# Per-head key normalisation in the RWKV element stage, moved from token-major sums and transposes to block-ones matmuls in feature-major layout

A Trainium2 kernel in Tile, reviewed for correctness before it was run.

## The reference

~~~python
import jax
import jax.numpy as jnp
from jax import lax
import numpy as np
D_MODEL = 2048
BATCH = 1
SEQ = 256
DEPTH = 1
RWKV_WIDTH = 1024
RWKV_HEAD_DIM = 64
RWKV_HEADS = RWKV_WIDTH // RWKV_HEAD_DIM
DECAY_LORA = 64
ICLR_LORA = 64
GN_EPS = 64e-5
MOBA_WIDTH = 1024
MOBA_HEAD_DIM = 64
MOBA_HEADS = MOBA_WIDTH // MOBA_HEAD_DIM
MOBA_BLOCK = 256
MOBA_TOPK = 3
QUERY_CHUNK = 16
RMS_EPS = 1e-6
NEG_INF = -1e30
IN_SPLITS = (RWKV_WIDTH, RWKV_WIDTH, RWKV_WIDTH, RWKV_WIDTH, DECAY_LORA, ICLR_LORA,
             MOBA_WIDTH, MOBA_WIDTH, MOBA_WIDTH, MOBA_WIDTH, D_MODEL, D_MODEL)
IN_COLS = 4 * RWKV_WIDTH + DECAY_LORA + ICLR_LORA + 4 * MOBA_WIDTH + 2 * D_MODEL
kernel_name = "hybrid_rwkv7_moba_gated_block"
def rms_norm(x, g):
    xf = x.astype(jnp.float32)
    xf = xf * lax.rsqrt(jnp.mean(xf * xf, axis=-1, keepdims=True) + RMS_EPS)
    return (xf * g.astype(jnp.float32)).astype(x.dtype)
def token_shift(p, mu):
    prev = jnp.pad(p, ((0, 0), (1, 0), (0, 0)))[:, :-1]
    return p + (prev - p) * mu
def rwkv7_mix(p_r, p_k, p_v, p_wd, p_ad, mu_r, mu_k, mu_v, mu_w, mu_a, w0, w_decay_up,
              a0, w_iclr_up, k_k, k_a, r_k, gn_w, gn_b):
    B, S, _ = p_r.shape
    H, N = RWKV_HEADS, RWKV_HEAD_DIM
    f32 = jnp.float32
    r = token_shift(p_r, mu_r)
    k = token_shift(p_k, mu_k)
    v = token_shift(p_v, mu_v)
    xw = token_shift(p_wd, mu_w)
    xa = token_shift(p_ad, mu_a)
    w = -jax.nn.softplus(-(w0 + jnp.tanh(xw) @ w_decay_up)) - 0.5
    decay = jnp.exp(-jnp.exp(w.astype(f32)))
    a = jax.nn.sigmoid(a0 + xa @ w_iclr_up)
    kk = (k * k_k).reshape(B, S, H, N).astype(f32)
    kk = kk / jnp.maximum(jnp.sqrt(jnp.sum(kk * kk, axis=-1, keepdims=True)), 1e-12)
    k = k * (1.0 + (a - 1.0) * k_a)
    def heads(t):
        return t.reshape(B, S, H, N).astype(f32)
    rh, kh, vh, wh, ah = heads(r), heads(k), heads(v), heads(decay), heads(a)
    bh = kk * ah
    xs = tuple(jnp.moveaxis(t, 1, 0) for t in (rh, wh, kh, vh, kk, bh))
    def step(state, inp):
        r_t, w_t, k_t, v_t, kk_t, b_t = inp
        sa = jnp.einsum('bhvk,bhk->bhv', state, -kk_t)
        state = (state * w_t[:, :, None, :]
                 + sa[..., None] * b_t[:, :, None, :]
                 + v_t[..., None] * k_t[:, :, None, :])
        y_t = jnp.einsum('bhvk,bhk->bhv', state, r_t)
        return state, y_t
    state0 = jnp.zeros((B, H, N, N), f32)
    _, y = lax.scan(step, state0, xs)
    y = jnp.moveaxis(y, 0, 1)
    mean = jnp.mean(y, axis=-1, keepdims=True)
    var = jnp.mean(jnp.square(y - mean), axis=-1, keepdims=True)
    y = ((y - mean) * lax.rsqrt(var + GN_EPS)).reshape(B, S, H * N)
    y = y * gn_w.astype(f32) + gn_b.astype(f32)
    bonus = jnp.sum(rh * kh * r_k.reshape(H, N).astype(f32), axis=-1, keepdims=True) * vh
    y = y + bonus.reshape(B, S, H * N)
    return y.astype(p_r.dtype)
def moba_attention(p_q, p_k, p_v, q_norm_w, k_norm_w):
    B, S, _ = p_q.shape
    H, Dh, BLK, C = MOBA_HEADS, MOBA_HEAD_DIM, MOBA_BLOCK, QUERY_CHUNK
    nb = -(-S // BLK)
    s_pad = nb * BLK
    n_sel = min(MOBA_TOPK, nb)
    scale = Dh ** -0.5
    q = rms_norm(p_q.reshape(B, S, H, Dh), q_norm_w).transpose(0, 2, 1, 3)
    k = rms_norm(p_k.reshape(B, S, H, Dh), k_norm_w).transpose(0, 2, 1, 3)
    v = p_v.reshape(B, S, H, Dh).transpose(0, 2, 1, 3)
    pad = ((0, 0), (0, 0), (0, s_pad - S), (0, 0))
    kb = jnp.pad(k, pad).reshape(B, H, nb, BLK, Dh)
    vb = jnp.pad(v, pad).reshape(B, H, nb, BLK, Dh)
    k_mean = jnp.mean(kb, axis=3)
    q_blk = jnp.arange(S) // BLK
    gate = jnp.einsum('bhsd,bhnd->bhsn', q, k_mean).astype(jnp.float32)
    past = jnp.arange(nb)[None, :] < q_blk[:, None]
    gate = jnp.where(past, gate, NEG_INF)
    _, sel = lax.top_k(gate, n_sel)
    sel_valid = jnp.arange(n_sel)[None, :] < q_blk[:, None]
    b_ix = jnp.arange(B)[:, None, None, None]
    h_ix = jnp.arange(H)[None, :, None, None]
    key_off = jnp.arange(BLK)
    def chunk(c):
        t0 = c * C
        blk = t0 // BLK
        q_c = lax.dynamic_slice_in_dim(q, t0, C, axis=2)
        sel_c = lax.dynamic_slice_in_dim(sel, t0, C, axis=2)
        valid_c = lax.dynamic_slice_in_dim(sel_valid, t0, C, axis=0)
        k_own = lax.dynamic_index_in_dim(kb, blk, axis=2, keepdims=False)
        v_own = lax.dynamic_index_in_dim(vb, blk, axis=2, keepdims=False)
        s_own = jnp.einsum('bhcd,bhjd->bhcj', q_c, k_own).astype(jnp.float32) * scale
        q_pos = t0 + jnp.arange(C)
        k_pos = blk * BLK + key_off
        s_own = jnp.where(k_pos[None, :] <= q_pos[:, None], s_own, NEG_INF)
        k_g = kb[b_ix, h_ix, sel_c]
        v_g = vb[b_ix, h_ix, sel_c]
        s_g = jnp.einsum('bhcd,bhckjd->bhckj', q_c, k_g).astype(jnp.float32) * scale
        s_g = jnp.where(valid_c[:, :, None], s_g, NEG_INF)
        logits = jnp.concatenate([s_own, s_g.reshape(B, H, C, n_sel * BLK)], axis=-1)
        probs = jax.nn.softmax(logits, axis=-1).astype(v.dtype)
        p_own = probs[..., :BLK]
        p_g = probs[..., BLK:].reshape(B, H, C, n_sel, BLK)
        return (jnp.einsum('bhcj,bhjd->bhcd', p_own, v_own)
                + jnp.einsum('bhckj,bhckjd->bhcd', p_g, v_g))
    o = lax.map(chunk, jnp.arange(S // C))
    return o.transpose(1, 0, 3, 2, 4).reshape(B, S, H * Dh)
def setup_inputs(seed: int = 0) -> dict:
    key = jax.random.key(seed)
    ks = jax.random.split(key, 24)
    f32 = jnp.float32
    L = DEPTH
    def nrm(k, shape, scale):
        return jax.random.normal(k, shape, f32) * scale
    n = jnp.arange(RWKV_WIDTH, dtype=f32) / (RWKV_WIDTH - 1)
    decay_speed = -7.0 + 5.0 * n ** 0.85
    return {
        "x": nrm(ks[0], (BATCH, SEQ, D_MODEL), 1.0),
        "norm_w": 1.0 + nrm(ks[1], (L, D_MODEL), 0.02),
        "w_in": nrm(ks[2], (L, D_MODEL, IN_COLS), D_MODEL ** -0.5),
        "mu_r": jax.random.uniform(ks[3], (L, RWKV_WIDTH), f32, 0.1, 0.9),
        "mu_k": jax.random.uniform(ks[4], (L, RWKV_WIDTH), f32, 0.1, 0.9),
        "mu_v": jax.random.uniform(ks[5], (L, RWKV_WIDTH), f32, 0.1, 0.9),
        "mu_w": jax.random.uniform(ks[6], (L, DECAY_LORA), f32, 0.1, 0.9),
        "mu_a": jax.random.uniform(ks[7], (L, ICLR_LORA), f32, 0.1, 0.9),
        "w0": decay_speed[None, :] + 0.5 + nrm(ks[8], (L, RWKV_WIDTH), 0.05),
        "w_decay_up": nrm(ks[9], (L, DECAY_LORA, RWKV_WIDTH), 0.5 * DECAY_LORA ** -0.5),
        "a0": nrm(ks[10], (L, RWKV_WIDTH), 0.1),
        "w_iclr_up": nrm(ks[11], (L, ICLR_LORA, RWKV_WIDTH), 0.5 * ICLR_LORA ** -0.5),
        "k_k": 0.85 + nrm(ks[12], (L, RWKV_WIDTH), 0.02),
        "k_a": 1.0 + nrm(ks[13], (L, RWKV_WIDTH), 0.02),
        "r_k": nrm(ks[14], (L, RWKV_WIDTH), 0.1),
        "gn_w": 1.0 + nrm(ks[15], (L, RWKV_WIDTH), 0.02),
        "gn_b": nrm(ks[16], (L, RWKV_WIDTH), 0.02),
        "q_norm_w": 1.0 + nrm(ks[17], (L, MOBA_HEAD_DIM), 0.02),
        "k_norm_w": 1.0 + nrm(ks[18], (L, MOBA_HEAD_DIM), 0.02),
        "w_proj_rwkv": nrm(ks[19], (L, RWKV_WIDTH, D_MODEL), RWKV_WIDTH ** -0.5),
        "w_proj_moba": nrm(ks[20], (L, MOBA_WIDTH, D_MODEL), MOBA_WIDTH ** -0.5),
        "w_out": nrm(ks[21], (L, D_MODEL, D_MODEL), D_MODEL ** -0.5),
    }
def reference(x, norm_w, w_in, mu_r, mu_k, mu_v, mu_w, mu_a, w0, w_decay_up, a0, w_iclr_up,
              k_k, k_a, r_k, gn_w, gn_b, q_norm_w, k_norm_w, w_proj_rwkv, w_proj_moba, w_out):
    split_at = [int(i) for i in np.cumsum(IN_SPLITS)[:-1]]
    B, S, _ = x.shape
    for layer in range(DEPTH):
        h = rms_norm(x, norm_w[layer])
        p = h @ w_in[layer]
        (p_r, p_k, p_v, z_a, p_wd, p_ad,
         p_q, p_kq, p_vq, z_b, g_a, g_b) = jnp.split(p, split_at, axis=-1)
        y_a = rwkv7_mix(p_r, p_k, p_v, p_wd, p_ad, mu_r[layer], mu_k[layer], mu_v[layer],
                        mu_w[layer], mu_a[layer], w0[layer], w_decay_up[layer], a0[layer],
                        w_iclr_up[layer], k_k[layer], k_a[layer], r_k[layer], gn_w[layer],
                        gn_b[layer])
        y_a = y_a * jax.nn.silu(z_a)
        y_b = moba_attention(p_q, p_kq, p_vq, q_norm_w[layer], k_norm_w[layer])
        y_b = y_b * jax.nn.silu(z_b)
        merged = (jax.nn.sigmoid(g_a) * (y_a @ w_proj_rwkv[layer])
                  + jax.nn.sigmoid(g_b) * (y_b @ w_proj_moba[layer]))
        x = x + merged @ w_out[layer]
    return x
_first_inputs = setup_inputs
def setup_inputs(seed=0):
    import zlib
    import numpy as np
    out = dict(_first_inputs(seed))
    spreads = {}
    factors = {'norm_w': 3.978,
     'mu_w': 41.811,
     'w_decay_up': 5.671,
     'a0': 4.204,
     'k_k': 64.0,
     'k_a': 7.824,
     'gn_w': 64.0,
     'gn_b': 64.0,
     'q_norm_w': 64.0,
     'k_norm_w': 64.0}
    for name, (base, spread) in spreads.items():
        noise = np.random.default_rng([zlib.crc32(name.encode()), seed]).standard_normal(out[name].shape)
        drawn = base * np.exp(spread * noise) if base else spread * noise
        out[name] = jnp.asarray(drawn.astype(out[name].dtype))
    for name, factor in factors.items():
        out[name] = (out[name] * factor).astype(out[name].dtype)
    return out
_narrow_inputs = setup_inputs
def setup_inputs(seed=0):
    out = dict(_narrow_inputs(seed))
    wider = {'k_k': 12.0, 'gn_w': 5.46, 'gn_b': 5.42, 'q_norm_w': 8.49, 'k_norm_w': 8.8}
    for name, times in wider.items():
        mean = out[name].mean()
        out[name] = (mean + times * (out[name] - mean)).astype(out[name].dtype)
    return out
_drawn_inputs = setup_inputs
def setup_inputs(seed=0):
    import zlib
    import numpy as np
    out = dict(_drawn_inputs(seed))
    spreads = {}
    factors = {}
    for name, (base, spread) in spreads.items():
        noise = np.random.default_rng([zlib.crc32(name.encode()), seed]).standard_normal(out[name].shape)
        drawn = base * np.exp(spread * noise) if base else spread * noise
        out[name] = jnp.asarray(drawn.astype(out[name].dtype))
    for name, factor in factors.items():
        out[name] = (out[name] * factor).astype(out[name].dtype)
    return out
~~~

## The kernel before

This version passed the check below.

Parts that the change does not touch are left out, as marked.

~~~python
import math
from contextlib import ExitStack
import concourse.bass as bass
import concourse.tile as tile
from concourse import mybir
from concourse.masks import make_identity
from concourse._compat import with_exitstack
F32 = mybir.dt.float32
F32R = mybir.dt.float32r
BF16 = mybir.dt.bfloat16
U8 = mybir.dt.uint8
AF = mybir.ActivationFunctionType
ALU = mybir.AluOpType
AX = mybir.AxisListType
P = 128
D = 2048
S = 256
KT = D // P
IN_COLS = 12416
GN_EPS = 64e-5
RMS_EPS = 1e-6
LAM = math.exp(-0.5)
C_R, C_K, C_V, C_ZA, C_WD = 0, 1024, 2048, 3072, 4096
C_Q, C_KQ, C_VQ, C_ZB = 4224, 5248, 6272, 7296
C_GA, C_GB = 8320, 10368
PV_NORM, PV_MUR, PV_MUK, PV_MUV, PV_W0, PV_A0 = 0, 16, 24, 32, 40, 48
PV_KK, PV_KA, PV_RK, PV_GW, PV_GB = 56, 64, 72, 80, 88
PV_MUWA, PV_QN, PV_KN, PV_N = 96, 97, 98, 99
@with_exitstack
def tile_hybrid_block(ctx: ExitStack, tc: tile.TileContext, x, pv, wdu, wau,
                      w_in, w_pr, w_pm, w_out, out):
    nc = tc.nc
    act, dve, pool, pe, sp = nc.scalar, nc.vector, nc.gpsimd, nc.tensor, nc.sync
    cp = ctx.enter_context(tc.tile_pool(name="cp", bufs=1))
    wp = ctx.enter_context(tc.tile_pool(name="wp", bufs=2))
    sb = ctx.enter_context(tc.tile_pool(name="sb", bufs=1))
    dp = ctx.enter_context(tc.tile_pool(name="dp", bufs=1, space=bass.MemoryType.DRAM))
    pm = ctx.enter_context(tc.tile_pool(name="pm", bufs=4, space=bass.MemoryType.PSUM))
    psd = ctx.enter_context(tc.tile_pool(name="psd", bufs=4, space=bass.MemoryType.PSUM))
    cnt = [0]
    def nm(s):
        cnt[0] += 1
        return f"{s}_{cnt[0]}"
    def T(tag, shape, dt=F32, bufs=1):
        return sb.tile(shape, dt, tag=tag, name=nm(tag), bufs=bufs)
    def PSM():
        return pm.tile([P, 512], F32, tag="pm", name=nm("pm"))
    def PSS():
        return psd.tile([P, 512], F32, tag="ps", name=nm("ps"))
    def C(name, shape, dt=F32):
        return cp.tile(shape, dt, tag=name, name=name)
    def f32(ap):
        return ap.bitcast(F32)
    xs = [[T(t, [P, 1024]) for t in row] for row in (("k", "cs"), ("a", "kk"))]
    def load_x(c0, c1):
        for t in range(2):
            sp.dma_start(xs[t][c0 // 1024][:, c0 % 1024:(c1 - 1) % 1024 + 1],
                         x[t * P:(t + 1) * P, c0:c1])
    load_x(0, 512)
    epsr = C("epsr", [P, 1])
    pool.memset(epsr, RMS_EPS)
    ident = C("ident", [P, P])
    make_identity(nc, ident)
    PV = C("pv", [P, PV_N])
    pool.dma_start(PV, pv)
    warm = C("warm", [P, 1])
    act.activation(warm, epsr, AF.Sqrt)
    epsg = C("epsg", [P, 1])
    pool.memset(epsg, GN_EPS)
    m2 = C("m2", [P, 2, 64], U8)
    mq = C("mq", [P, 2, P], U8)
    mtmp = T("LL1", [P, 3, P])
    mone = T("sg", [P, P])
    pool.memset(mone, 1.0)
    for i, (step, op) in enumerate(((1, ALU.is_gt), (1, ALU.is_ge), (-1, ALU.is_ge))):
        pool.affine_select(mtmp[:, i, :], mone, pattern=[[step, P]], compare_op=op, fill=0.0, base=0,
                           channel_multiplier=-step)
    for i in range(2):
        for p in range(2):
            sl = slice(64 * p, 64 * p + 64)
            dve.tensor_copy(m2[sl, i, :], mtmp[sl, i, sl])
    dve.tensor_copy(mq[:, 1, :], mtmp[:, 2, :])
    dve.tensor_copy(mq[:, 0, :], mone)
    bones = C("bones", [P, P], F32R)
    pool.memset(mone, 0.0)
    pool.memset(mone[0:64, 0:64], 1.0)
    pool.memset(mone[64:128, 64:128], 1.0)
    dve.tensor_copy(bones, mone)
    sel2 = C("sel2", [P, 2])
    pool.memset(sel2, 0.0)
    pool.memset(sel2[0:64, 0:1], 1.0)
    pool.memset(sel2[64:128, 1:2], 1.0)
    rst = C("rst", [P, 16, 65], BF16)
    pool.memset(rst, 1.0)
    pool.memset(rst[:, :, 0:1], 0.0)
    omu = C("omu", [P, 25])
    dve.tensor_scalar(omu[:, 0:24], PV[:, PV_MUR:PV_MUR + 24], -1.0, 1.0, ALU.mult, ALU.add)
    dve.tensor_scalar(omu[:, 24:25], PV[:, PV_MUWA:PV_MUWA + 1], -1.0, 1.0, ALU.mult, ALU.add)
    LL = [T(f"LL{p}", [P, 4, 4, 2, 64]) for p in range(2)]
    X64 = T("X64", [P, 16, 64])
    for ap in (LL[0], LL[1], X64):
        pool.memset(ap, 0.0)
    xh = C("xh", [P, KT, S], F32R)
    xl = C("xl", [P, KT, S], F32R)
    ssx = C("ssx", [P, 2, 2])
    rsx = C("rsx", [P, 2])
    rbc = C("rbc", [P, S])
    turned = {}
    def turn_x(*js):
        for j in js:
            turned[j] = pt = PSS()
            for t in range(2):
                for i in range(2):
                    k = 2 * j + i
                    pe.transpose(pt[:, i * S + t * P:i * S + (t + 1) * P],
                                 xs[t][k // 8][:, (k % 8) * P:(k % 8 + 1) * P], ident)
    def scale_hi(j, i):
        k = 2 * j + i
        act.activation(xh[:, k, :], turned[j][:, i * S:(i + 1) * S], AF.Identity,
                       scale=PV[:, PV_NORM + k:PV_NORM + k + 1])
    def scale_lo(j, i):
        k = 2 * j + i
        dve.scalar_tensor_tensor(xl[:, k, :], turned[j][:, i * S:(i + 1) * S],
                                 PV[:, PV_NORM + k:PV_NORM + k + 1], f32(xh[:, k, :]),
                                 ALU.mult, ALU.subtract)
    sqd = T("ep", [P, 1024])
    def square_x(t, hf):
        act.activation(sqd, xs[t][hf], AF.Square, accum_out=ssx[:, t, hf:hf + 1])
    def rms_x():
        dve.tensor_reduce(rsx, ssx, AX.X, ALU.add)
        act.activation(rsx, rsx, AF.Sqrt, bias=epsr, scale=1.0 / D)
        dve.reciprocal(rsx, rsx)
        pt = PSS()
        for t in range(2):
            pe.transpose(pt[:, t * P:(t + 1) * P], rsx[:, t:t + 1].to_broadcast([P, P]), ident)
        dve.tensor_copy(rbc, pt[:, 0:S])
    rbc2 = rbc.rearrange("p (o t) -> p o t", o=1).to_broadcast([P, 2, S])
    def normed(o, ps):
        dve.tensor_tensor(o.rearrange("p (f t) -> p f t", f=2), ps.rearrange("p (f t) -> p f t", f=2),
                          rbc2, ALU.mult)
    queue = []
    urgent = []
    done = set()
    def add_side(gen, mark=None):
        queue.append((gen, mark))
    def step(q):
        while q:
            gen, mark = q[0]
            try:
                next(gen)
                return
            except StopIteration:
# ... lines 153 to 161 left out
    def pump():
        step_urgent()
        step(queue)
    def drain(mark=None):
        while (queue or urgent) and (mark is None or mark not in done):
            step_urgent()
            step(queue)
    jobs = []
    def split_hi(job, i=None):
        if not i:
            job["hi"] = wp.tile([P, 1024], F32R, tag="hi", name=nm("hi"), bufs=3)
            job["src"] = job["raw"][:, job["hf"] * 1024:(job["hf"] + 1) * 1024]
        c = slice(0, 1024) if i is None else slice(512 * i, 512 * i + 512)
        act.activation(job["hi"][:, c], job["src"][:, c], AF.Copy)
    def split_lo(job, i=None):
        if not i:
            job["lo"] = wp.tile([P, 1024], F32R, tag="lo", name=nm("lo"), bufs=3)
        c = slice(0, 1024) if i is None else slice(512 * i, 512 * i + 512)
        dve.tensor_tensor(job["lo"][:, c], job["src"][:, c], f32(job["hi"][:, c]), ALU.subtract)
    loads = []
    def emit_load(j):
        wsrc, r0, nk, c0, w = loads[j]["spec"]
        raw = wp.tile([P, 2048], F32, tag="raw", name=nm("raw"), bufs=2)
# ... lines 185 to 192 left out
        if j < 2:
            load_x(*((512, 1024), (1024, 1536))[j])
    def chunk(wsrc, c0, w, kts, mm, post, pre=None, acc=None):
        nk = 2048 // w
        st = {}
# ... lines 198 to 205 left out
    def run_jobs(look):
# ... lines 207 to 232 left out
        def run(i):
# ... lines 234 to 239 left out
            pump()
        wt = PSS()
        with tc.manual_schedule(engines=ordered):
            for _ in range(8):
                pe.transpose(wt[:, 0:P], ident, ident)
            for j, i, turns, sqs in ((None, 0, (0, 1), ()), (None, 1, (), ()), (0, 2, (2, 3), ()),
                                     (1, 3, (), ((0, 0), (1, 0))), (2, 4, (4, 5), ((0, 1), (1, 1))),
                                     (3, 5, (6, 7), ())):
                if j is not None:
                    run(j)
                turn_x(*turns)
# ... lines 251 to 260 left out
    def mm_fm(mh, ml):
        def f(jb):
# ... lines 263 to 270 left out
            for i, fi, passes in order:
# ... lines 272 to 274 left out
                for ps in passes:
                    pe.matmul(o, (hi, hi, lo)[ps][:, i, cs], (mh, ml, mh)[ps](k),
                              start=(k == 0 and fi % 2 == 0 and ps == 0),
                              stop=(k == jb["last"] and ps == 2), skip_group_check=True)
        return f
    def mm_tm(sh, sl, cuts=((0, 0, 512), (1, 0, 512)), done=None):
        def f(jb):
            st, w, nk = jb["st"], jb["w"], jb["nk"]
            if jb["first"]:
                st["ps"] = [PSS() if i > 1 else PSM() for i in range(len(cuts))]
            hi = jb["hi"].rearrange("p (k c) -> p k c", k=nk)
            lo = jb["lo"].rearrange("p (k c) -> p k c", k=nk)
            order = [(i, q) for i in range(nk) for q in range(len(cuts))]
            for i, q in sorted(order, key=lambda e: e[1]) if jb is jobs[-1] else order:
# ... lines 289 to 291 left out
                ts, cs, end = slice(t * P, (t + 1) * P), slice(ca, cb), k == jb["last"]
                pe.matmul(o, sh[:, k, ts], hi[:, i, cs], start=(k == 0), stop=False)
                pe.matmul(o, sh[:, k, ts], lo[:, i, cs], start=False, stop=False)
                pe.matmul(o, sl[:, k, ts], hi[:, i, cs], start=False, stop=end)
                if end and done:
                    done(o, t, ca, cb)
# ... lines 298 to 300 left out
    R = [dict(), dict()]
# ... lines 302 to 318 left out
    def wa_post(st):
# ... lines 320 to 325 left out
        for i in range(2):
            src = wa[64 * i:64 * i + 64]
            for sl in (slice(0, 64), slice(64, 128)):
                act.activation(xx[sl, 2 * i, :], src, AF.Copy)
            for sl in (slice(0, 64), slice(64, 128)):
                dve.tensor_tensor(xx[sl, 2 * i + 1, :], src, f32(xx[64 * i:64 * i + 64, 2 * i, :]),
                                  ALU.subtract)
    def rsqrt_bc(n, eps_ap, scale):
        act.activation(n, n, AF.Sqrt, bias=eps_ap, scale=scale)
        dve.reciprocal(n, n)
    def head_sums(ps, parts, half):
        for i in range(2):
            fs = slice((2 * half + i) * S, (2 * half + i + 1) * S)
            for u in range(2):
                pe.matmul(ps[:, i * S:(i + 1) * S], bones, parts[u][:, fs], start=(u == 0),
                          stop=(u == 1))
    def rwkv_elem(g):
        r = R[g]
        lr = T("ep", [P, 2, 512])
        for i, src in enumerate((wdu, wau)):
            for sl in (slice(0, 64), slice(64, 128)):
                act.dma_start(lr[sl, i, :], src[:, g * 512:(g + 1) * 512])
        yield
        yield
        th = T("bk", [P, 2, 512], F32R)
        lw = T("lora", [P, 2, 512], F32R)
        act.activation(th[64:128], lr[64:128], AF.Copy)
        act.activation(lw[0:64], lr[0:64], AF.Copy)
        dve.tensor_tensor(lw[64:128], lr[64:128], f32(th[64:128]), ALU.subtract)
        yield
        sg = T("sg", [P, 4, 4, 65])
        a = T("a", [P, 4, S])
        pool.memset(sg[:, :, :, 0:1], 0.0)
        for half in range(2):
            pw, pa = PSS(), PSS()
            for i in range(2):
                fi = 2 * half + i
                col = 4 * g + fi
                fs = slice(fi * P, (fi + 1) * P)
                for j, ps in enumerate((pw, pa)):
                    o = ps[:, i * S:(i + 1) * S]
                    pe.matmul(o, lw[:, j, fs], xx[:, 2 * j, :], start=True, stop=False)
                    pe.matmul(o, lw[:, j, fs], xx[:, 2 * j + 1, :], start=False, stop=True)
                act.activation(sg[:, fi, :, 1:65],
                               pw[:, i * S:(i + 1) * S].rearrange("p (c t) -> p c t", c=4),
                               AF.Sigmoid, bias=PV[:, PV_W0 + col:PV_W0 + col + 1])
                act.activation(a[:, fi, :], pa[:, i * S:(i + 1) * S], AF.Sigmoid,
                               bias=PV[:, PV_A0 + col:PV_A0 + col + 1])
            yield
        cs = T("cs", [P, 16, 65])
        dve.tensor_tensor_scan(cs.rearrange("p a b -> p (a b)"), rst.rearrange("p a b -> p (a b)"),
                               sg.rearrange("p f c t -> p (f c t)"), 0.0, ALU.mult, ALU.add)
        yield
        cc = T("sg", [P, 16, 65])
        dve.tensor_tensor(cc, cs, cs[:, :, 32:33].to_broadcast([P, 16, 65]), ALU.subtract)
        yield
        ep = T("ep", [P, 4, 4, 65])
        em = T("cs", [P, 4, 4, 65])
        act.activation(ep.rearrange("p f c t -> p (f c) t"), cc, AF.Exp, scale=-LAM)
        act.activation(em.rearrange("p f c t -> p (f c) t"), cc, AF.Exp, scale=LAM)
        fac = T("fac", [P, 4, 3])
        dve.tensor_tensor(fac, ep[:, :, 0:3, 64], em[:, :, 1:4, 0], ALU.mult)
        r["fac"] = fac
        yield
        k = r["k"]
        kk = T("kk", [P, 4, S])
        sn = T("bk", [P, 2, 1024])
        sq = sn[:, 0, :].rearrange("p (f t) -> p f t", f=4)
        for fi in range(4):
            col = 4 * g + fi
            dve.tensor_scalar(kk[:, fi, :], k[:, fi, :], PV[:, PV_KK + col:PV_KK + col + 1], None,
                              ALU.mult)
        act.activation(sq, kk, AF.Square)
        yield
        pn = PSS()
        pn4 = pn[:, 0:16].rearrange("p (c f e) -> p c f e", c=2, f=4)
        for c in range(2):
            for fi in range(4):
                pe.matmul(pn4[:, c, fi, :], sq[:, fi, c * P:(c + 1) * P], sel2, start=True, stop=True)
        n = T("n", [P, 16])
        act.activation(n, pn[:, 0:16], AF.Sqrt)
        dve.tensor_scalar(n, n, 1e-12, None, ALU.max)
        dve.reciprocal(n, n)
        nx = sn[:, 1, :].rearrange("p (a b) -> p a b", b=64)
        dve.tensor_copy(nx, n.rearrange("p (a o) -> p a o", o=1).to_broadcast([P, 16, 64]))
        yield
        yield
        for half in range(2):
            pb = PSS()
            for i in range(2):
                fi = 2 * half + i
                for c in range(2):
                    pe.transpose(pb[:, i * S + c * P:i * S + (c + 1) * P],
                                 nx[:, c * 8 + 2 * fi:c * 8 + 2 * fi + 2, :].rearrange(
                                     "p a b -> p (a b)"), ident)
            v = kk[:, 2 * half:2 * half + 2, :].rearrange("p f t -> p (f t)")
            dve.tensor_tensor(v, v, pb, ALU.mult)
        yield
        ar = T("ar", [P, 4, 4, 2, 64])
        r["ar"], r["ep"] = ar, ep
        kk4 = kk.rearrange("p f (c t) -> p f c t", c=4)
        dve.tensor_tensor(ar[:, :, :, 0, :], kk4, ep[:, :, :, 0:64], ALU.mult)
        t1 = sq
        for fi in range(4):
            col = 4 * g + fi
            dve.tensor_scalar(t1[:, fi, :], a[:, fi, :], -1.0, PV[:, PV_KA + col:PV_KA + col + 1],
                              ALU.add, ALU.mult)
        yield
        dve.scalar_tensor_tensor(k, t1, 1.0, k, ALU.add, ALU.mult)
        yield
        dve.scalar_tensor_tensor(a, kk, -1.0, a, ALU.mult, ALU.mult)
        yield
        bk = T("bk", [P, 4, 4, 2, 64])
        r["bk"] = bk
        a4 = a.rearrange("p f (c t) -> p f c t", c=4)
        k4 = k.rearrange("p f (c t) -> p f c t", c=4)
        for p in range(2):
            sl = slice(64 * p, 64 * p + 64)
            dve.tensor_tensor(bk[sl, :, :, p, :], a4[sl], em[sl, :, :, 1:65], ALU.mult)
            pool.tensor_tensor(bk[sl, :, :, 1 - p, :], k4[sl], em[sl, :, :, 1:65], ALU.mult)
            yield
    def rwkv_r(g):
        r = R[g]
        rr, k, ep, ar, bk = r["r"], r["k"], r["ep"], r["ar"], r["bk"]
        dve.tensor_tensor(ar[:, :, :, 1, :], rr.rearrange("p f (c t) -> p f c t", c=4),
                          ep[:, :, :, 1:65], ALU.mult)
        yield
        for fi in range(4):
            col = 4 * g + fi
            dve.scalar_tensor_tensor(rr[:, fi, :], rr[:, fi, :], PV[:, PV_RK + col:PV_RK + col + 1],
                                     k[:, fi, :], ALU.mult, ALU.mult)
        yield
        rv = rr.rearrange("p f t -> p (f t)")
        rh, rl = T("a", [P, 1024], F32R), T("cs", [P, 1024], F32R)
        act.activation(rh, rv, AF.Copy)
        dve.tensor_tensor(rl, rv, f32(rh), ALU.subtract)
        r["rr"] = (rh, rl)
        yield
        for fi in range(4):
            pss = [PSS() for _ in range(2)]
            for c in range(4):
                for p in range(2):
                    sl = slice(64 * p, 64 * p + 64)
                    pe.matmul(pss[p][:, c * P:(c + 1) * P],
                              bk[sl, fi, c].rearrange("p a t -> p (a t)"),
                              ar[sl, fi, c].rearrange("p a t -> p (a t)"), start=True, stop=True)
            for p in range(2):
                dve.copy_predicated(
                    LL[p][:, fi].rearrange("p c a t -> p c (a t)"),
                    m2.rearrange("p a t -> p (a t)").rearrange("p (o t) -> p o t", o=1)
                    .to_broadcast([P, 4, P]),
                    pss[p].rearrange("p (c t) -> p c t", c=4))
            yield
        G = T("sg", [64, 32, 32])
        gd = dp.tile([4, 4, 4, 32, 32], F32, tag="gd", name=nm("gd"))
        for b in range(4):
            h = b % 2
# ... lines 483 to 486 left out
        Ti = T("kk", [64, 32, 32])
        pool.memset(Ti, 0.0)
        pool.memset(Ti.rearrange("p a b -> p (a b)")[:, 0:1024:33], 1.0)
        r["G"], r["Ti"] = G, Ti
    def inverse(g):
        r = R[g]
        G, Ti = r["G"], r["Ti"]
        for j in range(31):
# ... lines 495 to 498 left out
            trow = Ti[:, j:j + 1, 0:j + 1]
            dve.tensor_tensor(tv, gcol.to_broadcast([64, nt, j + 1]),
                              trow.to_broadcast([64, nt, j + 1]), ALU.mult)
            dst = Ti[:, j + 1:32, 0:j + 1]
            dve.tensor_tensor(dst, dst, tv, ALU.add)
            if j % 2:
                yield
        td = dp.tile([4, 16, 32, 32], F32, tag="td", name=nm("td"))
        act.dma_start(td.rearrange("b h t s -> (b h) t s"), Ti)
        DB = T("cs", [P, 2, 16, 32])
# ... lines 509 to 514 left out
    def merge(g):
# ... lines 516 to 520 left out
        yield
        pbt = [PSS() for _ in range(2)]
        for i in range(2):
            lo, hi = slice(64 * i, 64 * i + 32), slice(64 * i + 32, 64 * i + 64)
            for fi in range(4):
                for c in range(4):
                    hc = fi * 4 + c
                    pe.matmul(pbt[i][hi, hc * 32:hc * 32 + 32], LL[i][lo, fi, c, 0, 32:64],
                              Dn[lo, hc, :], start=True, stop=True)
            act.activation(BT[hi].rearrange("p a b -> p (a b)"), pbt[i][hi, :], AF.Copy)
        yield
        px = [PSS() for _ in range(2)]
        for i in range(2):
            lo, hi = slice(64 * i, 64 * i + 32), slice(64 * i + 32, 64 * i + 64)
            for hc in range(16):
                pe.matmul(px[i][lo, hc * 32:hc * 32 + 32], BT[hi, hc, :], X64[hi, hc, 32:64],
                          start=True, stop=True)
            act.activation(X64[lo, :, 32:64], px[i][lo, :].rearrange("p (a b) -> p a b", b=32),
                           AF.Copy)
        yield
    yaT = C("yaT", [P, 8, S])
    def rwkv_tr(g):
        r = R[g]
        v, bk, rr = r["v"], r["bk"], r["r"]
        UV = T("UV", [P, 4, 2, 4, 64])
        BK = T("BK", [P, 3, 512])
        r["UV"], r["BK"] = UV, BK
        pool.memset(UV[0:64, :, 0], 0.0)
        pool.memset(UV[64:128, :, 1], 0.0)
        for cp_ in range(2):
            ps = PSS()
            for fi in range(4):
                pe.transpose(ps[:, fi * P:(fi + 1) * P], v[:, fi, cp_ * P:(cp_ + 1) * P], ident)
            p4 = ps.rearrange("q (f p e) -> q f p e", f=4, p=2)
            for cc in range(2):
                sl = slice(64 * cc, 64 * cc + 64)
                for p in range(2):
                    so = slice(64 - 64 * p, 128 - 64 * p)
                    act.activation(UV[so, 2 * cp_ + cc, p], p4[sl, :, p, :], AF.Copy)
            yield
        for half in range(2):
            ps = PSS()
            fs = slice(2 * half, 2 * half + 2)
            head_sums(ps, r["rr"], half)
            ya = yaT[:, 4 * g + 2 * half:4 * g + 2 * half + 2, :]
            dve.tensor_tensor(ya.rearrange("p f t -> p (f t)"),
                              v[:, fs, :].rearrange("p f t -> p (f t)"), ps, ALU.mult)
            for i in range(2):
                col = 4 * g + 2 * half + i
                dve.tensor_scalar(ya[:, i, :], ya[:, i, :], PV[:, PV_GB + col:PV_GB + col + 1], None,
                                  ALU.add)
            yield
        for c in range(3):
            ps = PSS()
            for fi in range(4):
                pe.transpose(ps[:, fi * P:(fi + 1) * P],
                             bk[:, fi, c].rearrange("p a t -> p (a t)"), ident)
            act.activation(BK[:, c, :], ps, AF.Copy)
            yield
    def zipped(a, b):
# ... lines 581 to 589 left out
    def rwkv_mid(g):
        yield
        yield from zipped(inverse(g), rwkv_tr(g))
        yield from merge(g)
    def chunk_sums(ps, c0, c, which, UV, ar, St):
        for fi in range(4):
            for p in range(2):
                pe.matmul(ps[64 * p:64 * p + 64, c0 + 64 * fi:c0 + 64 * fi + 64],
                          LL[p][:, fi, c, which, :], UV[:, c, p, fi, :], start=(fi == 0),
                          stop=(c == 0), skip_group_check=True)
        if c:
            for fi in range(4):
                for p in range(2):
                    sl = slice(64 * p, 64 * p + 64)
                    pe.matmul(ps[sl, c0 + 64 * fi:c0 + 64 * fi + 64], ar[sl, fi, c, which, :],
                              St[sl, fi, :], start=False, stop=True, skip_group_check=True)
    def rwkv_v(g):
        r = R[g]
        ar, UV, BK, fac = r["ar"], r["UV"], r["BK"], r["fac"]
        heads = [(p, fi, slice(64 * p, 64 * p + 64), slice(64 * fi, 64 * fi + 64))
                 for fi in range(4) for p in range(2)]
        St = None
        for c in range(4):
            ps = PSS()
            Zs = T("Zs", [P, 256])
            chunk_sums(ps, 0, c, 0, UV, ar, St)
            act.activation(Zs, ps[:, 0:256], AF.Copy)
            yield
            ps = PSS()
            for p, fi, sl, cols in heads:
                pe.matmul(ps[sl, cols], X64[sl, fi * 4 + c, :], Zs[sl, cols], start=True, stop=True)
            for p in range(2):
                sl = slice(64 * p, 64 * p + 64)
                act.activation(UV[sl, c, p], ps[sl, 0:256].rearrange("q (f e) -> q f e", f=4),
                               AF.Copy)
            yield
            nSt = None
            if c < 3:
                ps = PSS()
                for p, fi, sl, cols in heads:
                    pe.matmul(ps[sl, cols], BK[:, c, fi * P + 64 * p:fi * P + 64 * p + 64],
                              UV[:, c, p, fi, :], start=True, stop=True)
                nSt = T("St", [P, 4, 64], bufs=2)
                ps4 = ps[:, 0:256].rearrange("p (f v) -> p f v", f=4)
                if c:
                    dve.tensor_tensor(nSt, St, ps4, ALU.add)
                    ps4 = nSt
                dve.tensor_tensor(nSt, ps4, fac[:, :, c:c + 1].to_broadcast([P, 4, 64]), ALU.mult)
            if c % 2 == 0:
                py = PSS()
            chunk_sums(py, (c % 2) * 256, c, 1, UV, ar, St)
            St = nSt
            if c % 2:
                urgent.append(group_norm(g, c // 2, py))
            yield
    def group_norm(g, cp_, py):
        py8 = py.rearrange("p (h e) -> p h e", h=8)
        st = T("st", [P, 2, 8])
        def bc(ap, n=P, h=8):
            return ap.rearrange("p (h o) -> p h o", o=1).to_broadcast([n, h, 64])
        dve.tensor_reduce(st[:, 0, :], py8, AX.X, ALU.add)
        dve.tensor_scalar(st[:, 0, :], st[:, 0, :], 1.0 / 64, None, ALU.mult)
        YY = T("a", [P, 2, 8, 64])
        Y, y2 = YY[:, 0], YY[:, 1]
        dve.tensor_tensor(Y, py8, bc(st[:, 0, :]), ALU.subtract)
        act.activation(y2, Y, AF.Square)
        yield
# ... lines 657 to 666 left out
        yield
        ps = PSS()
        Yf = y2.rearrange("p h e -> p (h e)")
        for fi in range(4):
            pe.transpose(ps[:, fi * P:(fi + 1) * P], Yf[:, fi * P:(fi + 1) * P], ident)
        for fi in range(4):
            ya = yaT[:, 4 * g + fi, cp_ * P:(cp_ + 1) * P]
# ... lines 674 to 677 left out
    M = [dict(), dict()]
    oT = C("oT", [P, 8, S])
    def qk_post(key, g):
        tag = ("qn", "kn")["qk".index(key)]
        def trans(qn):
# ... lines 683 to 687 left out
            yield
            for half in range(2):
                ps = PSS()
                for i in range(2):
                    fi = 2 * half + i
                    for t in range(2):
                        pe.transpose(ps[:, i * S + t * P:i * S + (t + 1) * P],
                                     qn[:, t, fi * P:(fi + 1) * P], ident)
                act.activation(qT[:, 2 * half:2 * half + 2, :].rearrange("p f t -> p (f t)"), ps,
                               AF.Identity, scale=w)
            yield
        def post(st):
            qn = T("qkn", [P, 2, 512])
            ss = T("ss" + key, [P, 2, 8])
            for t in range(2):
                sq = T("qsq", [P, 512])
                act.activation(sq, st["ps"][t], AF.Square, scale=rsx[:, t:t + 1])
                dve.tensor_reduce(ss[:, t, :], sq.rearrange("p (h e) -> p h e", h=8), AX.X, ALU.add)
            ssf = ss.rearrange("p t h -> p (t h)")
            rsqrt_bc(ssf, epsr, 1.0 / 64)
            for t in range(2):
                dve.tensor_scalar(ss[:, t, :], ss[:, t, :], rsx[:, t:t + 1], None, ALU.mult)
            for t in range(2):
                dve.tensor_tensor(qn[:, t, :].rearrange("p (h e) -> p h e", h=8),
                                  st["ps"][t].rearrange("p (h e) -> p h e", h=8),
                                  ss[:, t, :].rearrange("p (h o) -> p h o", o=1).to_broadcast(
                                      [P, 8, 64]), ALU.mult)
            urgent.append(trans(qn))
# ... lines 716 to 723 left out
    def moba(g):
        q, k, v = M[g]["q"], M[g]["k"], M[g]["v"]
        smt = [T(t, [P, 2, 512]) for t in ("sg", "cs")]
        for ap in smt:
            pool.memset(ap, -1e30)
        yield
        prs = T("bk", [P, 2, 2, 512])
        pts = T("ar", [P, 2, 2, 4, P])
        us = [dict(u=u, nh=2 if u else 4, nk=S if u else P) for u in range(3)]
        halves = [slice(0, 64), slice(64, 128)]
        po = []
        def logits(w):
            u, nh, nk = w["u"], w["nh"], w["nk"]
            pss = [PSS() for _ in range(2)]
            for i in range(nh):
                fi = i if u == 0 else 2 * (u - 1) + i
                for p, rows in enumerate(halves):
                    pe.matmul(pss[p][:, i * nk:(i + 1) * nk],
                              q[rows, fi, 0:P] if u == 0 else q[rows, fi, P:S],
                              k[rows, fi, 0:nk], start=True, stop=True)
            if u == 0:
                mask = mq[:, 1:2, :].to_broadcast([P, 4, P])
            else:
                mask = mq.rearrange("p a t -> p (a t)").rearrange(
                    "p (o t) -> p o t", o=1).to_broadcast([P, 2, S])
            w["Pr"], w["sum"] = [], []
            for p in range(2):
                sm = smt[u > 0][:, p, :].rearrange("p (a b) -> p a b", a=nh)
                dve.copy_predicated(sm, mask, pss[p].rearrange("p (f t) -> p f t", f=nh))
                mx = T("mx", [P, 4], bufs=2)
                dve.tensor_reduce(mx[:, 0:nh], sm, AX.X, ALU.max)
                dve.tensor_scalar(mx[:, 0:nh], mx[:, 0:nh], -0.125, None, ALU.mult)
                Pr = prs[:, u % 2, p, :].rearrange("p (a b) -> p a b", a=nh)
                sums = T("smx", [P, 4], bufs=4)
# ... lines 758 to 762 left out
        def normal(w, p):
            nh, nk, sums, Pr = w["nh"], w["nk"], w["sum"][p], w["Pr"][p]
            dve.reciprocal(sums[:, 0:nh], sums[:, 0:nh])
            dve.tensor_tensor(Pr, Pr, sums[:, 0:nh].rearrange(
                "p (h o) -> p h o", o=1).to_broadcast([P, nh, nk]), ALU.mult)
        def turn(w, p):
            ps = PSS()
            for i in range(4):
                pe.transpose(ps[:, i * P:(i + 1) * P],
                             prs[:, w["u"] % 2, p, i * P:(i + 1) * P], ident)
            act.activation(pts[:, w["u"] % 2, p].rearrange("p a t -> p (a t)"), ps, AF.Copy)
        def pv(w):
            u = w["u"]
            pt = pts[:, u % 2]
            if u < 2:
                po.append(PSS())
            o = po[-1]
            for i in range(4 if u == 0 else 2):
                fi = i if u == 0 else 2 * (u - 1) + i
                for b in range(1 if u == 0 else 2):
                    for p, rows in enumerate(halves):
                        col = slice(fi * P + 64 * p, fi * P + 64 * p + 64)
                        pe.matmul(o[rows, fi * P:(fi + 1) * P], v[:, b, col],
                                  pt[:, p, i if u == 0 else 2 * i + b, :],
                                  start=(b == 0), stop=(b == (u > 0)), skip_group_check=True)
            if u != 1:
                t = slice(0, P) if u == 0 else slice(P, S)
                act.activation(oT[:, 4 * g:4 * g + 4, t], o.rearrange("p (f t) -> p f t", f=4),
                               AF.Copy)
        logits(us[0])
        yield
# ... lines 794 to 821 left out
    def z_post(key, i, tag):
        def post(st):
            zs = T(tag, [P, 2, 512])
            zsil[key, i] = zs
            for j in range(2):
                sg = T("qsq", [P, 512])
                normed(zs[:, j, :], st["ps"][j])
                act.activation(sg, zs[:, j, :], AF.Sigmoid)
                dve.tensor_tensor(zs[:, j, :], zs[:, j, :], sg, ALU.mult)
        return post
    def y_split(key, src):
        for i in range(2):
# ... lines 834 to 844 left out
            dve.tensor_tensor(y, y, zs, ALU.mult)
            act.activation(hv, y, AF.Copy)
            yield
            dve.tensor_tensor(lv, y, f32(hv), ALU.subtract)
            yield
    def fm_y(key):
# ... lines 851 to 853 left out
    def pb_post(i):
        def post(st):
            mt = T(("ar", "sg")[i % 2], [P, 2, 512])
            for j in range(2):
                m1 = mt[:, j, :]
# ... lines 859 to 862 left out
    def pa_post(i):
        def post(st):
            if not mh_t:
                mh_t.append(cp.tile([P, KT, S], F32R, tag="xh", name="mgh"))
                ml_t.append(cp.tile([P, KT, S], F32R, tag="xl", name="mgl"))
            mt = T(("cs", "kk")[i % 2], [P, 2, 512])
            for j in range(2):
# ... lines 870 to 874 left out
                lv = ml_t[0][:, f0:f0 + 2, :].rearrange("p f t -> p (f t)")
                act.activation(hv, m, AF.Copy)
                dve.tensor_tensor(lv, m, f32(hv), ALU.subtract)
        return post
    def out_pre(i, st_x):
# ... lines 880 to 925 left out
    for i in range(2):
        post = z_post("a", i, ("qkn", "lora")[i])
        if i == 1:
            post = then(post, (y_split("b", oT), None), (y_split("a", yaT), "y"))
        chunk(w_in, C_ZA + 512 * i, 512, KT, fm_x, post)
    for ki, key in enumerate("ab"):
# ... lines 932 to 937 left out
    for i in range(4):
        sx = {}
        cuts = ((0, 0, 512), (1, 0, 256), (1, 256, 512)) if i == 3 else ((0, 0, 512), (1, 0, 512))
        chunk(w_out, 512 * i, 512, KT, out_mm(cuts, out_done(i, sx)), lambda st: None,
              pre=out_pre(i, sx))
    run_jobs(2)
    drain()
_W = ["w_in", "w_proj_rwkv", "w_proj_moba", "w_out"]
def kernel(**inputs):
# ... lines 947 to 970 left out
    for name, v in feeds.items():
        arrays[f"in_{name}_dram"] = v
        args.append(nc.dram_tensor(f"in_{name}_dram", v.shape, mybir.dt.from_np(v.dtype),
                                   kind="ExternalInput").ap())
    args.append(nc.dram_tensor("out_0_dram", (S, D), F32, kind="ExternalOutput").ap())
    with tile.TileContext(nc, schedule_with_timeline_sim=True) as tc:
        tile_hybrid_block(tc, *args)
    r = run_bass_kernel_spmd(nc, [arrays], core_ids=[0])
    return r.results[0]["out_0_dram"].reshape(1, S, D)
~~~

## The change

The per-head L2 norm of `kk` is computed directly in the feature-major layout that `kk` already has. The squares are split into an F32R high and low part, and the existing `head_sums` multiplies them by the block-ones matrix `bones`, so every partition of a head receives the sum over its 64 features. Square root, clamp, reciprocal and multiply then run on `[P, 512]` halves. This drops `sel2`, eight thin fp32 matmuls, the broadcast copy, eight transposes and one pipeline step per group.

~~~diff
--- before.py
+++ after.py
@@ -85,12 +85,8 @@
     pool.memset(mone, 0.0)
     pool.memset(mone[0:64, 0:64], 1.0)
     pool.memset(mone[64:128, 64:128], 1.0)
     dve.tensor_copy(bones, mone)
-    sel2 = C("sel2", [P, 2])
-    pool.memset(sel2, 0.0)
-    pool.memset(sel2[0:64, 0:1], 1.0)
-    pool.memset(sel2[64:128, 1:2], 1.0)
     rst = C("rst", [P, 16, 65], BF16)
     pool.memset(rst, 1.0)
     pool.memset(rst[:, :, 0:1], 0.0)
     omu = C("omu", [P, 25])
@@ -396,31 +392,22 @@
             dve.tensor_scalar(kk[:, fi, :], k[:, fi, :], PV[:, PV_KK + col:PV_KK + col + 1], None,
                               ALU.mult)
         act.activation(sq, kk, AF.Square)
         yield
-        pn = PSS()
-        pn4 = pn[:, 0:16].rearrange("p (c f e) -> p c f e", c=2, f=4)
-        for c in range(2):
-            for fi in range(4):
-                pe.matmul(pn4[:, c, fi, :], sq[:, fi, c * P:(c + 1) * P], sel2, start=True, stop=True)
-        n = T("n", [P, 16])
-        act.activation(n, pn[:, 0:16], AF.Sqrt)
-        dve.tensor_scalar(n, n, 1e-12, None, ALU.max)
-        dve.reciprocal(n, n)
-        nx = sn[:, 1, :].rearrange("p (a b) -> p a b", b=64)
-        dve.tensor_copy(nx, n.rearrange("p (a o) -> p a o", o=1).to_broadcast([P, 16, 64]))
-        yield
+        sqv = sq.rearrange("p f t -> p (f t)")
+        sqh, sql = (T(t, [P, 1024], F32R) for t in ("sg", "ar"))
+        act.activation(sqh, sqv, AF.Copy)
+        dve.tensor_tensor(sql, sqv, f32(sqh), ALU.subtract)
         yield
         for half in range(2):
-            pb = PSS()
-            for i in range(2):
-                fi = 2 * half + i
-                for c in range(2):
-                    pe.transpose(pb[:, i * S + c * P:i * S + (c + 1) * P],
-                                 nx[:, c * 8 + 2 * fi:c * 8 + 2 * fi + 2, :].rearrange(
-                                     "p a b -> p (a b)"), ident)
+            pn = PSS()
+            head_sums(pn, (sqh, sql), half)
+            n = sn[:, 1, 512 * half:512 * half + 512]
+            act.activation(n, pn, AF.Sqrt)
+            dve.tensor_scalar(n, n, 1e-12, None, ALU.max)
             v = kk[:, 2 * half:2 * half + 2, :].rearrange("p f t -> p (f t)")
-            dve.tensor_tensor(v, v, pb, ALU.mult)
+            dve.reciprocal(n, n)
+            dve.tensor_tensor(v, v, n, ALU.mult)
         yield
         ar = T("ar", [P, 4, 4, 2, 64])
         r["ar"], r["ep"] = ar, ep
         kk4 = kk.rearrange("p f (c t) -> p f c t", c=4)
~~~

## The check

The check is the build for the chip, then a run in the instruction-level simulator with its race detector on. The run must end, and the outputs must be finite and agree with the reference within bounds. The ways it can end:

A. it passes
B. a data race: two accesses to the same memory (SBUF, PSUM or DRAM) that nothing orders, a PSUM bank conflict among them
C. a semaphore race: a wait that different increments can meet, or an increment or clear that is not ordered with a wait and can change what the wait sees
D. deadlock or hang: instructions wait on each other for ever, whether the build finds the cycle, the simulator stops, or the run times out
E. NaN or inf turns up in an output or on the way
F. wrong values: finite, but they differ from the reference by more than the check allows
G. a read of memory that was never written or still holds another tile's data, or an access out of bounds
H. the build refuses the kernel: no space, an operand or instruction that the hardware rules do not allow, or a check of the builder such as low-precision accumulation
I. the chip stops the program with an error

## The review, before the run

**Slot "sg" (`sqh`).** The previous holder is `cc`. Its only readers are the two Exp activations that make `ep` and `em`, issued before `sqh` is written. The next holder in the RWKV chain is `G` in `rwkv_r`, issued after `head_sums` has read `sqh`. The slot already holds `[P, 16, 65]` fp32, 4160 bytes, so 4096 bytes fit.

**Slot "ar" (`sql`).** This place deserves the least trust, because the slot is now taken earlier in `rwkv_elem` than before. For g=1 the previous holder in the RWKV chain is group 0's `ar`, last read by `chunk_sums(py, ..., 1, ...)` at c=3 of `rwkv_v(0)`.
- `step` advances only `q[0]` until it ends, so side generators on the queue run one after another.
- Interleaving elem(1) with v(0) would already have broken the old version. `group_norm(0, 0, ...)` takes "a" mid-way through v(0), while elem's `a` lives from its fourth segment to the `bk` products.
- The visible urgent code takes "a", "st", "qn" and "kn", never "ar".
- Within elem, the new `ar = T("ar", ...)` is first written after all eight matmuls that read the halves of `sqh` and `sql`. Slot release therefore points backwards in program order and forms no cycle.

**A post between the two segments.** `sqh` and `sql` live across one yield, so a job post can fall between their writing and reading.
- `ar` already lived across many posts, so no post in that period can use "ar".
- "sg" was free from the end of `cc` until `G`. A hidden post taking "sg" exactly there would collide. The visible posts of that phase use "qkn", "qsq" and "ss"; `pb_post`, which uses "ar" and "sg", belongs to the late projections. The risk is small but not fully closed by the excerpt.

**Slot "bk" (`sn`).** `sq` is half 0 and `n` is half 1, split into 512-column pieces. `t1 = sq` overwrites the squares only after `sqh` and `sql` have read them; Tile orders this. `bk` takes the slot after `t1` is consumed by the update of `k`.

**PSUM.** Each half takes one `PSS()` bank. `head_sums` writes columns 0–255 and then 256–511, each as start/stop over u=0,1. The second group's start clears the bank's written bits only after the first group has finished, and the data stays. The Sqrt reads all 512 written columns. `rwkv_tr` already uses the same pattern. Four slots with one consumer each do not run out.

**Layout.** `sq` flattens as f·256+t. `head_sums` slices `(2*half+i)*S`, which matches `kk[:, 2*half:2*half+2, :]`. `bones` is two 64×64 blocks of ones, so each output partition holds its own head's sum at that token. This is the broadcast the old transposes produced.

**Types.** `act.activation(sqh, sqv, AF.Copy)` followed by a subtraction of `f32(sqh)` is the idiom of `rh`/`rl`. Both matmul operands are F32R, and `n` is a plain fp32 view.

**Numerics.** The hi/lo split keeps nearly fp32 accuracy and `bones` is exact. Squares reach the order of 1e4, so the sums are far from zero. `lo` may be negative, but it is tiny beside `hi`, so the Sqrt argument does not go negative. The clamp at 1e-12 stands before the reciprocal.

**Yields.** There is one fewer per group, so side work finishes a pump sooner. The visible uses of `then` and `urgent` add generators from posts or, for `group_norm`, from `rwkv_v`, so a generator starts only once its data exists. `group_norm(0, 1)` finishes its three visible segments before elem(1) reaches `a`; that stretch precedes the edit.

**Removed names.** `sel2`, `nx` and the "n" tile have no other use in the shown text. A use of `sel2` in a hidden line would stop the build, which is unlikely.

Chances: A 92%, B 1%, C 0.5%, D 2%, E 0.5%, F 1.5%, G 1%, H 1.3%, I 0.2%.

Forecast: A.

## The result

The version passed the check. It also gave the right result on a Trainium2 chip.

## An earlier try

An earlier version of this change deadlocked:

~~~text
DeadlockException: Deadlock detected!
Tile kk_534_3895 (needed by I-3896, InstMemset from kernel.py::479) is waiting for a slot of tag 'kk' of pool 'sb' (bufs=1); all of that tag's slots are held by kk_465_3419.
Tile v_474_3457 (needed by I-3458, InstActivation from kernel.py::402) is waiting for a slot of tag 'v' of pool 'sb' (bufs=1); all of that tag's slots are held by v_387_2988.
Tile k_545_3975 (needed by I-3977, InstTensorTensor from kernel.py::139) is waiting for a slot of tag 'k' of pool 'sb' (bufs=1); all of that tag's slots are held by k_295_2186.
Tile r_592_4309 (needed by I-4311, InstTensorTensor from kernel.py::139) is waiting for a slot of tag 'r' of pool 'sb' (bufs=1); all of that tag's slots are held by r_337_2594.
Tile pm_600_4330 (needed by I-4332, InstMatmult from kernel.py::276) is waiting for a slot of tag 'pm' of pool 'pm' (bufs=4); all of that tag's slots are held by pm_508_3654, pm_509_3655, pm_554_4005, pm_555_4006.
Tile raw_608_4396 (needed by I-4397, InstDMACopy from kernel.py::191) is waiting for a slot of tag 'raw' of pool 'wp' (bufs=2); all of that tag's slots are held by raw_585_4245, raw_597_4324.
[cut]
~~~

From that version to this one:

~~~diff
--- before.py
+++ after.py
@@ -80,22 +80,18 @@
             sl = slice(64 * p, 64 * p + 64)
             dve.tensor_copy(m2[sl, i, :], mtmp[sl, i, sl])
     dve.tensor_copy(mq[:, 1, :], mtmp[:, 2, :])
     dve.tensor_copy(mq[:, 0, :], mone)
     bones = C("bones", [P, P], F32R)
     pool.memset(mone, 0.0)
     pool.memset(mone[0:64, 0:64], 1.0)
     pool.memset(mone[64:128, 64:128], 1.0)
     dve.tensor_copy(bones, mone)
-    sel2 = C("sel2", [P, 2])
-    pool.memset(sel2, 0.0)
-    pool.memset(sel2[0:64, 0:1], 1.0)
-    pool.memset(sel2[64:128, 1:2], 1.0)
     rst = C("rst", [P, 16, 65], BF16)
     pool.memset(rst, 1.0)
     pool.memset(rst[:, :, 0:1], 0.0)
     omu = C("omu", [P, 25])
     dve.tensor_scalar(omu[:, 0:24], PV[:, PV_MUR:PV_MUR + 24], -1.0, 1.0, ALU.mult, ALU.add)
     dve.tensor_scalar(omu[:, 24:25], PV[:, PV_MUWA:PV_MUWA + 1], -1.0, 1.0, ALU.mult, ALU.add)
     LL = [T(f"LL{p}", [P, 4, 4, 2, 64]) for p in range(2)]
     X64 = T("X64", [P, 16, 64])
     for ap in (LL[0], LL[1], X64):
@@ -392,31 +388,31 @@
         sn = T("bk", [P, 2, 1024])
         sq = sn[:, 0, :].rearrange("p (f t) -> p f t", f=4)
         for fi in range(4):
             col = 4 * g + fi
             dve.tensor_scalar(kk[:, fi, :], k[:, fi, :], PV[:, PV_KK + col:PV_KK + col + 1], None,
                               ALU.mult)
         act.activation(sq, kk, AF.Square)
         yield
         sqv = sq.rearrange("p f t -> p (f t)")
-        sqh, sql = T("v", [P, 1024], F32R), sn[:, 1, :]
+        sqh, sql = (T(t, [P, 1024], F32R) for t in ("sg", "ar"))
         act.activation(sqh, sqv, AF.Copy)
-        sql = T("ar", [P, 1024], F32R)
         dve.tensor_tensor(sql, sqv, f32(sqh), ALU.subtract)
         yield
         for half in range(2):
             pn = PSS()
             head_sums(pn, (sqh, sql), half)
             n = sn[:, 1, 512 * half:512 * half + 512]
             act.activation(n, pn, AF.Sqrt)
             dve.tensor_scalar(n, n, 1e-12, None, ALU.max)
             v = kk[:, 2 * half:2 * half + 2, :].rearrange("p f t -> p (f t)")
-            dve.tensor_tensor(v, v, n, ALU.divide)
+            dve.reciprocal(n, n)
+            dve.tensor_tensor(v, v, n, ALU.mult)
         yield
         ar = T("ar", [P, 4, 4, 2, 64])
         r["ar"], r["ep"] = ar, ep
         kk4 = kk.rearrange("p f (c t) -> p f c t", c=4)
         dve.tensor_tensor(ar[:, :, :, 0, :], kk4, ep[:, :, :, 0:64], ALU.mult)
         t1 = sq
         for fi in range(4):
             col = 4 * g + fi
             dve.tensor_scalar(t1[:, fi, :], a[:, fi, :], -1.0, PV[:, PV_KA + col:PV_KA + col + 1],
~~~

## Which parts matter

Each of these was run through the same check:

- the change without its part at lines 89 to 92 (from `sel2 = C("sel2", [P, 2])`) of the kernel before: passed the check

## Why

**The slot under `sqh` decides this change, and the earlier try shows it.** That try put `sqh` in tag "v". Its build stopped with "Tile v_474_3457 (needed by I-3458, InstActivation from kernel.py::402) is waiting for a slot of tag 'v'", held by `v_387_2988`. Counting from line 392 of the earlier text, line 402 is `act.activation(sqh, sqv, AF.Copy)`, so the waiter is `sqh`.

Code order of holder and waiter:
1. `v_387` is written first. The only "v" data in the visible RWKV text is `r["v"]`.
2. `sqh` comes second, in `rwkv_elem`.
3. `rwkv_tr` reads `r["v"]` third, in its transposes and in the multiply that makes `ya`.

Taking `v_387` as the value tile of the same group, the later `sqh` waits for a release that stands behind readers later still. One of those readers depends on `sqh`, and one is enough to hold the slot. The `ya` multiply needs `head_sums` over `r["rr"]`. That needs the updated `k`, which needs `t1 = sq`. `t1` cannot overwrite the squares until the copy into `sqh` has read them. The circle is closed whatever order the engines take.

The line "Tile kk_534_3895 (needed by I-3896, InstMemset from kernel.py::479)" follows from this. It is the memset of `Ti`, later in code order than elem's `kk`. It waits for `kk`, whose readers wait for the norm.

**Why "sg" holds.** The previous holder in the chain is `cc`. Both Exp activations that read it are issued two yields before `sqh`. The next holder in the chain, `G`, is allocated in `rwkv_r`, after `head_sums` has read `sqh`. Every wait in this chain points back in code order.

**Why "ar" holds.** `sql` has its last reader in `head_sums(pn, (sqh, sql), half)`. Only then does `ar = T("ar", [P, 4, 4, 2, 64])` take the slot. Group 0's `ar` must have been read out by `rwkv_v(0)` before group 1's `sql`. `step` advances only `q[0]`, and the pass agrees.

**PSUM.** `head_sums` finishes both passes `u` for columns 0–255 before it opens columns 256–511 of the same bank. By the Trainium skill's PSUM page, a starting matmul clears the written bits of the whole bank on the quadrants it writes but keeps its data. With the loops swapped (`u` outside, `i` inside), the second start would clear the first group's bits. On a chip the low part would then overwrite the high sum instead of adding to it. Not run.

**Overlay in `sn`.** `n` uses `sn[:, 1, ...]` and the squares use `sn[:, 0, :]`, so they are disjoint. `t1` reuses half 0 only after both split instructions have read it.

**Numbers.** `bones` holds ones in its two diagonal 64×64 blocks and zeros elsewhere, so each partition gets its own head's sum. The clamp `dve.tensor_scalar(n, n, 1e-12, None, ALU.max)` precedes the reciprocal. Placed after it, the clamp would not guard a zero sum. Not run.

**The part left out.** Keeping `sel2` also passed, so its removal is tidying and carries nothing.

**Not settled.** The passing version also replaced `ALU.divide` by a reciprocal and a multiply. The deadlock stopped the build first, so whether the divide form passes is not run. The trace does not print which group `v_387` belongs to. The accuracy without `sql` is not run.

## On a chip

This version also gave the right result on a Trainium2 chip, so the result itself is not left open.

## The review in hindsight

The forecast was right. The deciding step was to trace the two borrowed slots in code order: `cc` fully read before `sqh`, `G` after it, and `ar` first written "after all eight matmuls". That is the check the earlier "v" choice fails, though the review named the "ar" slot, not the slot under `sqh`, as the place of least trust.

One argument is unsound: "`ar` already lived across many posts, so no post in that period can use "ar"." The old `ar` was first written after the second half-loop. The new `sql` is written one yield before that loop, in a window the old lifetime never covered. A post that used "ar" briefly there would have been harmless before and would now stand between the write and the reads of `sql`. The correct statement was the one made for "sg": a small risk not fully closed. The pass shows that nothing harmful sits there.

The PSUM point was well made: the loop order inside `head_sums` keeps the second start from damaging the first group.

## What to carry to other kernels

When a scratch tile borrows a single-buffered tag, list the previous holder's last reader and the next holder's first write in code order. If the last reader comes later than the scratch and depends on it, the build deadlocks, as the "v" slot did. Moving a tag's first write earlier opens a new window, and the old lifetime proves nothing about that window. When two accumulation groups share a PSUM bank and quadrant and each begins with its own start, finish one before starting the other.
